# A change to a kernel

A Trainium2 kernel in raw Bass. Each change is traced through the code before it is run; then its result is given, and at the end why.

## The inputs

From the reference program:

~~~python
D_MODEL = 1024
BATCH = 1
SEQ = 256
DEPTH = 2
N_HEADS = 8
HEAD_DIM = 64
QK_WIDTH = 2 * N_HEADS * HEAD_DIM
V_WIDTH = N_HEADS * 2 * HEAD_DIM
Q_BLOCK = 128
ATTN_SCALE = HEAD_DIM ** -0.5
CONV_WIDTH = 31
D_FF = 3584
N_EXPERTS = 8
TOP_K = 2
PLE_DIM = 256
N_EVEN = (DEPTH + 1) // 2
N_ODD = DEPTH // 2
NORM_EPS = 1e-6
LN_EPS = 1e-5
kernel_name = 'hybrid_diffattn_conformer_moe_ple'
~~~

The reference program's inputs, by name, type and shape:

~~~text
x: float32 [1, 256, 1024]
p: float32 [2, 1, 256, 256]
mix_norm_g: float32 [2, 1024]
ffn_norm_g: float32 [2, 1024]
attn_w_qkv: float32 [1, 1024, 3072]
attn_w_o: float32 [1, 1024, 1024]
attn_g_q: float32 [1, 2, 64]
attn_g_k: float32 [1, 2, 64]
attn_lam_q1: float32 [1, 64]
attn_lam_k1: float32 [1, 64]
attn_lam_q2: float32 [1, 64]
attn_lam_k2: float32 [1, 64]
attn_g_sub: float32 [1, 128]
conv_w_pw1: float32 [1, 1024, 2048]
conv_b_pw1: float32 [1, 2048]
conv_w_dw: float32 [1, 31, 1024]
conv_b_dw: float32 [1, 1024]
conv_ln_g: float32 [1, 1024]
conv_ln_b: float32 [1, 1024]
conv_w_pw2: float32 [1, 1024, 1024]
conv_b_pw2: float32 [1, 1024]
ffn_w_gate: float32 [1, 1024, 3584]
ffn_w_up: float32 [1, 1024, 3584]
ffn_w_down: float32 [1, 3584, 1024]
moe_w_router: float32 [1, 1024, 8]
moe_b_router: float32 [1, 8]
moe_w_gate: float32 [1, 8, 1024, 3584]
moe_w_up: float32 [1, 8, 1024, 3584]
moe_w_down: float32 [1, 8, 3584, 1024]
ple_w_proj: float32 [2, 256, 1024]
ple_norm_g: float32 [2, 1024]
ple_gate_norm_g: float32 [2, 1024]
ple_w_gate: float32 [2, 1024, 1024]
~~~

## The kernel

This version passes the check below. Parts that the changes do not touch are left out, as marked.

~~~python
from contextlib import ExitStack
import concourse.bass as bass
from concourse import mybir
F32 = mybir.dt.float32
F32R = mybir.dt.float32r
I32 = mybir.dt.int32
ACT = mybir.ActivationFunctionType
ALU = mybir.AluOpType
AX = mybir.AxisListType.X
P = 128
CW = 512
UNIT = 2 * CW
# ... lines 13 to 15 left out
CG = 32
RING = 14
SPLIT = 4
def program(nc, x, p, mix_norm_g, ffn_norm_g, attn_w_qkv, attn_w_o, attn_g_q, attn_g_k,
# ... lines 20 to 24 left out
    _, S, D = x.shape
    T = S // P
    KT = D // P
    FF = ffn_w_gate.shape[2]
    STEPS = FF // CW
    NE = moe_w_router.shape[2]
# ... lines 31 to 35 left out
    LIGHT = P // 2
    HW = CW // 2
    GW = 2 * CW
    GROUPS = 4
    EXTRA = P // 4
    QW = HW // 2
    NQ = 4
# ... lines 43 to 45 left out
    NENT = 2 * NE
# ... lines 47 to 59 left out
    U_MOE = U_PROJ1 + 2
# ... lines 61 to 65 left out
    with ExitStack() as ctx:
        def sb(name, shape, dt=F32, to=ctx):
            return to.enter_context(nc.sbuf_tensor(name, shape, dt))
        def sem(name):
            return ctx.enter_context(nc.semaphore(name))
# ... lines 71 to 78 left out
        ident = sb("identity", [P, P])
# ... lines 80 to 91 left out
        xel, sgl, hTl, selTl = overlay(
# ... lines 93 to 95 left out
        hrow, = overlay(("h_rows", [P, T, D], F32))
# ... lines 97 to 101 left out
        xehi, xelo, rows_g, rows_x = overlay(("job_act_hi", [P, KT, P], F32R), ("job_act_lo", [P, KT, P], F32R),
# ... lines 103 to 106 left out
        sg, hid, hThi, hTlo, ysb, sel, selg, selT = overlay(
# ... lines 108 to 111 left out
        _, hTf, _, selgl, _, hidl, sell = overlay(
# ... lines 113 to 119 left out
        _, ylo, yhi, _, selT_r = overlay(
            ("before_expert_out_lo", [P, 3 * T * CW], F32), ("expert_out_lo", [P, D], F32R),
            ("expert_out_hi", [P, D], F32R), ("before_one_hot_T_r", [P, 2 * T * P], F32), ("one_hot_T_r", [P, S], F32R))
        xe = sg[:, 1, :].rearrange("p (k n) -> p k n", k=KT)
# ... lines 124 to 143 left out
        ps = ctx.enter_context(nc.psum_tensor("psum", [P, 8, CW], F32))
# ... lines 145 to 245 left out
        rows_ready = sem("gathered_rows_ready")
        rows_done = sem("gathered_rows_done")
        extra_rows_ready = sem("extra_rows_ready")
        extra_rows_done = sem("extra_rows_done")
        xe_ready = sem("gather_ready")
# ... lines 251 to 266 left out
        xe_done = sem("gather_done")
        selg_done = sem("one_hot_gated_done")
        xehi_done = sem("gather_hi_done")
        xelo_done = sem("gather_lo_done")
        selT_ready = sem("one_hot_T_ready")
        selT_done = sem("one_hot_T_done")
# ... lines 273 to 278 stand in the diff
        dve_seq = sem("dve_seq")
        act_seq = sem("act_seq")
        tile_done = sem("gate_tile_done")
        emb1_saved = sem("embedding_1_saved")
        emb1_in = sem("embedding_1_in")
# ... lines 284 to 290 left out
        def after(n, per, j):
            return n if j is None else j * per + n
# ... lines 293 to 297 left out
        DOWN = [24, 48, 72, 80]
        UNITS = [8, 8, 8, 4]
# ... lines 300 to 315 left out
            def add(self, ins):
                ins.then_inc(self.s, 1)
                self.n += 1
                return self.n
            def wait(self, n):
                self.eng.wait_ge(self.s, n)
            def step(self, ins):
                self.wait(self.add(ins))
        def raw(u):
            return ring[:, (u // 2) % RING, (u % 2) * UNIT:(u % 2 + 1) * UNIT]
# ... lines 326 to 333 left out
        def _(sp):
            def load(piece, src, j, kt=4):
                slot = piece % RING
                if piece >= RING:
                    sp.wait_ge(lo_done, after(2 * (piece - RING) + 2, JOB, j))
                dst = ring[:, slot, :].rearrange("p (t n) -> p t n", t=kt)
                sp.dma_start(dst, src).then_inc(piece_in[slot], 16)
# ... lines 341 to 344 left out
            def feed_forward(first, wg, wu, wd, j=None, proj=None):
                def rows(at, s):
# ... lines 347 to 377 left out
            def rows(at, wd, s, j):
# ... lines 379 to 392 left out
            def big_half(h, wg, wu, wd):
                first, j = U_MOE // 2, 1 + h
# ... lines 395 to 440 left out
            sp.wait_ge(rows_ready, after(2, 2, last))
# ... lines 442 to 451 left out
        def _(pool):
            pool.memset(ident[:, :], 0.0).then_inc(pool_seq, 1)
# ... lines 454 to 467 left out
            pool.dma_start(rbias[:, :], moe_b_router.broadcast_to([P, NE])).then_inc(late_in, 16)
            def embedding_inputs(i):
                pool.dma_start((pnat, pnat1)[i][:, :, :], p[i, 0].rearrange("(t p) d -> p t d", p=P)).then_inc(p_in, 16)
                if i:
                    pool.wait_ge(alo_done, 24)
                    pool.dma_start(ysb[:, :], ffn_norm_g[1:2, :].broadcast_to([P, D])).then_inc(g_in, 16)
# ... lines 474 to 484 left out
        def _(pe):
# ... lines 486 to 491 left out
            def linear_unit(u, i, banks, tiles, j=None, ah=ahi, al=alo):
                wait_unit(u, j)
                s = u % SPLIT
                for k in range(2):
                    kt = 2 * i + k
                    cols = slice(k * CW, (k + 1) * CW)
                    for t in range(tiles):
                        rows = slice(t * P, (t + 1) * P)
# ... lines 500 to 502 left out
            def linear_tiles(first, banks, j):
                for t in range(T):
                    rows = slice(t * P, (t + 1) * P)
# ... lines 506 to 517 left out
            def transpose_half(src, half, banks=4):
                for b in range(2):
                    bank = banks + 2 * half + b
# ... lines 521 to 595 left out
            pe.transpose(ps[:, 0, 0:NV], stage_v, ident[0:NV, 0:NV]).then_inc(vecsT_ready, 1)
# ... lines 597 to 600 left out
            for c in range(NQKV):
# ... lines 602 to 616 left out
                if c == 0:
# ... lines 618 to 620 left out
                    pe.transpose(ps[:, 6, P:2 * P], stage_t[1], ident[:, :]).then_inc(tapsT_ready, 1)
# ... lines 622 to 676 left out
            def p_part(u, j, k, t, banks):
                wait_unit(u + k, j)
                s = (u + k) % SPLIT
                for half in range(2):
                    rows, cols = slice(t * P, (t + 1) * P), slice(half * CW, (half + 1) * CW)
# ... lines 682 to 721 left out
            for c in range(4):
                pe.wait_ge(chunk_free, C_PW1 + c - 1)
                for i in range(4):
# ... lines 725 to 728 left out
                    for k in range(2):
                        kt = 2 * i + k
                        for b in range(4):
                            cols = slice(k * CW + b * P, k * CW + (b + 1) * P)
                            bank, at = 2 * (c % 2) + b // 2, (b % 2) * S
# ... lines 734 to 750 left out
            for ch in range(KT):
# ... lines 752 to 755 left out
                for k in range(TAPG):
                    for g in range(4):
                        rows = slice(g * CG, (g + 1) * CG)
# ... lines 759 to 771 left out
            for kt in range(KT):
# ... lines 773 to 775 left out
                for t in range(T):
                    rows = slice(t * P, (t + 1) * P)
                    for a in (ahi, alo):
                        last = pe.matmul(ps[:, 0, 2 * t * NE:2 * (t + 1) * NE], a[:, kt, rows], wr2[:, kt, :],
# ... lines 780 to 786 left out
            pe.matmul(ps[:, 1, 0:2 * NE], upper[:, :], m, start=True, stop=False, skip_group_check=True)
            pe.matmul(ps[:, 1, NE:2 * NE], ones[:, :], m[:, 0, :], start=False, stop=True,
                      skip_group_check=True).then_inc(cnt_ready, 1)
            for t in range(T):
                last = pe.matmul(ps[:, 3, 0:NE], ones[:, :], m[:, t, :], start=t == 0, stop=t == T - 1)
            last.then_inc(cnt_ready, 1)
            def gather_rows(slots, bank):
                if slots == LIGHT:
                    for t in range(T):
                        for half in range(2):
# ... lines 797 to 802 stand in the diff
                            last = pe.matmul(ps[:, bank + half, :], sel[:, t, :], hrow[:, t, half * CW:(half + 1) * CW],
                                             start=t == 0, stop=t == T - 1)
                        last.then_inc(rows_ready, 1)
            def gather_transpose(slots, bank, n, j):
                for half in range(1 if slots == LIGHT else 2):
                    pe.wait_ge(rows_done, after(n + (2 if slots == LIGHT else half + 1), 2, j))
                    for k in range(4):
                        last = pe.transpose(ps[:, bank + half, k * P:(k + 1) * P],
                                            rows_g[:, half, k * P:(k + 1) * P], ident[:, :])
                    last.then_inc(xe_ready, 2 if slots == LIGHT else 1)
            p_plain(1, 1).then_inc(lo_done, 2)
# ... lines 814 to 821 stand in the diff
                for t in range(T):
                    last = pe.transpose(ps[:, bank, t * P:(t + 1) * P], selg[:, t, :], ident[:, :])
                last.then_inc(selT_ready, 1)
            def next_rows(j, slots, bank=6):
                pe.wait_ge(selT_done, j + 1)
                pe.wait_ge(sel_done, j + 2)
                gather_rows(slots, bank)
            def full_scatter(half, t):
                tokens, cols = slice(t * P, (t + 1) * P), slice(half * CW, (half + 1) * CW)
                pe.matmul(ps[:, 2 + 2 * half + t, :], selT_r[:, tokens], yhi[:, cols], start=True, stop=False)
                pe.matmul(ps[:, 2 + 2 * half + t, :], selT_r[:, tokens], ylo[:, cols],
                          start=False, stop=True).then_inc(sc_ready, 1)
            def light_scatter(done, banks):
                pe.wait_ge(ylo_done, 2 * done + 2)
                for n in range(4):
                    t, rows = n // 2, slice(n % 2 * LIGHT, (n % 2 + 1) * LIGHT)
                    tokens = slice(t * P, (t + 1) * P)
# ... lines 839 to 848 stand in the diff
                    slot = (u // 2) % RING
                    pe.wait_ge(piece_in[slot],
# ... lines 851 to 872 stand in the diff
                            light_transpose(middle)
                        if s == 0 and unit == GATE[0] and i == 3 and pair is not None:
                            pe.wait_ge(scl_done, 4)
                            for half in range(2):
                                pe.wait_ge(ylo_done, 4 * pair + (half + 5))
                                for t in range(T):
                                    full_scatter(half, t)
# ... lines 880 to 893 stand in the diff
                pe.wait_ge(xe_done, j + 2)
                for s in range(GROUPS):
                    pe.wait_ge(gsilu_done, step(s))
                    if s == 2 and (last_job or between):
                        pe.wait_ge(selT_done, done + 1)
                    light_linear(GATE[s], s, 0, s - 1 if s else None)
                    if s == 0:
                        pe.wait_ge(sc_done, 4 * done + 4)
                    if s in (1, 2):
                        light_down(s - 1)
                    if s == 1:
                        if embedding:
                            pe.wait_ge(e_done, 2)
                        select_transpose(done, 2 if last_job else 6)
                    light_linear(UP[s], s, 1)
                if not (last_job or between):
# ... lines 910 to 912 left out
                if not (last_job or between):
                    gather_transpose(P, 6, 2, j)
                light_down(3)
                if between:
                    light_scatter(done, (1, 2, 3, 6))
                if last_job:
# ... lines 919 to 926 stand in the diff
                def wide_unit(u, hi, lo, banks, first, last):
                    wait_unit(u, j)
                    for half in range(2):
                        cols = slice(half * CW, (half + 1) * CW)
                        ins = three(ps[:, banks + half, :], hi, lo, whi[:, u % SPLIT, cols], wlo[:, u % SPLIT, cols],
                                    first, last)
                    ins.then_inc(unit_used, 1)
                def small_linear(unit, s, banks, middle=None):
                    for i in range(UNITS[s]):
                        if s < 3:
                            wide_unit(U_MOE + unit + i, xehi[:, i, :], xelo[:, i, :], banks, i == 0, i == KT - 1)
                        else:
                            linear_unit(U_MOE + unit + i, i, banks, 1, j, xehi, xelo)
                        if middle is not None and i == (3 if s < 3 else 0):
                            small_transpose(middle)
                        if s == 0 and unit == GATE[0] and i == 3:
                            light_scatter(j - 1, (4, 5, 3, 2))
# ... lines 944 to 949 left out
                def small_down(s):
                    pe.wait_ge(ghTlo_done, step(s + 1))
                    for kt in range(UNITS[s]):
# ... lines 953 to 955 left out
                        rows = slice(kt * P, (kt + 1) * P)
# ... lines 957 to 974 left out
            def big_half(h):
# ... lines 976 to 978 left out
                def wide_unit(unit, hi, lo, banks, first, last):
                    pe.wait_ge(big_lo_done, unit + 1)
                    s = (U_MOE + unit) % SPLIT
                    for half in range(2):
                        cols = slice(half * CW, (half + 1) * CW)
                        ins = three(ps[:, banks + half, :], hi, lo, whi[:, s, cols], wlo[:, s, cols], first, last)
                    ins.then_inc(unit_used, 1)
                def narrow_unit(unit, i, bank):
                    pe.wait_ge(big_lo_done, unit + 1)
# ... lines 988 to 1006 left out
                def extra_down(unit, s, kt):
                    pe.wait_ge(big_lo_done, unit + 1)
                    w = raw(U_MOE + unit)
                    per = UNITS[s] // NQ
# ... lines 1011 to 1045 left out
                def down_section(s):
                    pe.wait_ge(ghTlo_done, GROUPS + seen + s + 1)
                    def main(kt):
                        rows = slice(kt * P, (kt + 1) * P)
                        wide_unit(BDOWN[s] + kt, hThi_row[:, rows], hTlo_row[:, rows], 4,
# ... lines 1051 to 1055 left out
                def in_gate(s):
                    def behind(i):
                        if s == 0 and i == 0:
                            for t in range(T):
                                for q in range(NQ):
                                    ins = pe.matmul(ps[quarters[q], 7, 0:HW], sell[:, t, :],
                                                    hrow[:, t, q * HW:(q + 1) * HW], start=t == 0, stop=t == T - 1)
                            ins.then_inc(extra_rows_ready, 1)
                        if s == 0 and i == 2:
                            pe.wait_ge(extra_rows_done, 1)
                            for k in range(2):
                                ins = pe.transpose(ps[:, 7, k * P:(k + 1) * P], rows_x[:, k * P:(k + 1) * P], ident[:, :])
                            ins.then_inc(xel_ready, 1)
# ... lines 1069 to 1075 stand in the diff
                            pe.wait_ge(sc_done, 12)
                            pe.wait_ge(selg_done, 3)
                            pe.wait_ge(selgl_done, 1)
                            for t in range(T):
                                ins = pe.transpose(ps[:, 2, t * P:(t + 1) * P], selg[:, t, :], ident[:, :])
                            ins.then_inc(selT_ready, 1)
                            for t in range(T):
                                ins = pe.transpose(ps[:, 3, t * P:(t + 1) * P], selgl[:, t, :], ident[:, :])
# ... lines 1084 to 1101 left out
                for s in (one, two):
# ... lines 1103 to 1109 left out
                    linear_section(BUP[s], s, 2, HW, in_up(s))
                pe.wait_ge(sel_done, 3 + h)
                gather_rows(LIGHT, 1)
# ... lines 1113 to 1115 left out
                gather_transpose(LIGHT, 0, 2, 1 + h)
                down_section(two)
            def big_extra_scatter():
                pe.wait_ge(yl_done, 1)
                for half in range(2):
# ... lines 1121 to 1127 stand in the diff
            big_extra_scatter()
            pe.wait_ge(tab_done, 1)
            pairs, last = job_counts(pe)
            with pe.Fori(0, pairs) as i:
                light_job(2 * i + 3, pair=i)
                small_job(2 * i + 4)
            light_job(last, last_job=True, pair=pairs)
# ... lines 1135 to 1138 left out
        def _(act):
            def split_hi(u, j):
# ... lines 1141 to 1144 left out
                act.activation(whi[:, u % SPLIT, :], raw(u), ACT.Copy).then_inc(hi_done, 1)
            split = Splitter(split_hi)
            own = Order(act, act_seq)
            rows = [(V_MIX, mix_norm_g, 16), (V_FFN, ffn_norm_g, 16), (V_PLEG, ple_gate_norm_g, 16),
# ... lines 1149 to 1183 left out
            def qk_transposed(c):
                act.wait_ge(qkT_ready, c + 1)
                dst, gain = (qT, V_GQ) if c < 2 else (kT, V_GK)
# ... lines 1187 to 1191 left out
            for c in range(NQKV):
                q = U_QKV + 4 * c + 3
                pair = ps[:, 2 * (c % 2):2 * (c % 2) + 2, :]
                if c < 4:
# ... lines 1196 to 1199 left out
                    act.activation(xn[:, :, CW:D], pair, ACT.Square).then_inc(qk_sq, 1)
# ... lines 1201 to 1204 left out
                else:
                    split.to(q + 4)
                    act.wait_ge(unit_used, q + 1)
                    act.activation(v_sb[:, :, (c - 4) * CW:(c - 3) * CW], pair, ACT.Copy).then_inc(v_done, 1)
            act.activation(ident_r[:, :], ident[:, :], ACT.Copy)
            act.activation(mask_r[:, :], mask[:, :], ACT.Copy).then_inc(mask_r_done, 1)
            act.wait_ge(late_in, 16 * N_LATE)
            act.activation(wr2[:, :, 0:NE], wr[:, :, :], ACT.Copy).then_inc(wr_done, 1)
# ... lines 1213 to 1226 left out
            def head_out(h):
# ... lines 1228 to 1232 left out
                act.activation(xn[:, :, h * P:(h + 1) * P],
                               ps[:, 6 + h % 2, 0:S].rearrange("p (t n) -> p t n", t=T),
                               ACT.Copy).then_inc(o_done, 1)
            split.to(U_WO + 4)
            exps(0)
            for h in range(H):
# ... lines 1239 to 1243 left out
                act.activation(amixT[:, h % 2, :], ps[:, 4 + h % 2, 0:3 * P], ACT.Copy).then_inc(amT_done, 1)
# ... lines 1245 to 1250 left out
            def feed_forward(u0, n0, j, job):
                u = u0
                def hidden_hi(n):
                    act.wait_ge(hT_ready, after(n, STEPS, job))
                    act.activation(hThi[:, :, :], ps[:, 2:4, :], ACT.Copy).then_inc(hThi_done, 1)
# ... lines 1256 to 1282 left out
            act.activation(pThi[:, :, :], ps[:, 4, :].rearrange("p (k n) -> p k n", k=2),
                           ACT.Copy).then_inc(pThi_done, 1)
# ... lines 1285 to 1334 left out
            act.activation(xn[:, 1, S:2 * S], ps[:, 4, 0:S], ACT.Copy).then_inc(rbc_done, 1)
# ... lines 1336 to 1366 left out
            for b in range(KT):
# ... lines 1368 to 1370 left out
                if b % 2:
                    act.wait_ge(cs_done, b + 1)
                    act.activation(ahi[:, b - 1:b + 1, :], csq[:, b - 1:b + 1, :], ACT.Copy).then_inc(ahi_done, 1)
            split.to(U_PW2 + 6)
            act.wait_ge(pT_ready, 2)
            act.activation(pT1[:, :, :], ps[:, 7, :].rearrange("p (k n) -> p k n", k=2), ACT.Copy).then_inc(pThi_done, 1)
# ... lines 1377 to 1386 left out
            def gather_hi(n, j):
                for b in range(2):
                    act.wait_ge(xe_ready, after(n + b + 1, 2, j))
                    act.activation(xehi[:, 4 * b:4 * b + 4, :],
                                   ps[:, 6 + b, :].rearrange("p (k n) -> p k n", k=4),
                                   ACT.Copy).then_inc(xehi_done, 1)
            def rows_copy(slots, bank, n, j):
                if slots == LIGHT:
                    act.wait_ge(rows_ready, after(n + 2, 2, j))
                    act.activation(rows_g[:, 0, :], ps[:, bank, :], ACT.Copy).then_inc(rows_done, 2)
                else:
                    for half in range(2):
                        act.wait_ge(rows_ready, after(n + half + 1, 2, j))
                        act.activation(rows_g[:, half, :], ps[:, bank + half, :], ACT.Copy).then_inc(rows_done, 1)
            def gather_light(n, j, bank=7, last_alone=False):
                act.wait_ge(xe_ready, after(n + 2, 2, j))
# ... lines 1403 to 1429 stand in the diff
                    if s == 1:
                        act.wait_ge(selT_ready, done + 1)
                        act.activation((selT if last_job else selT_r)[:, :], ps[:, 2 if last_job else 6, 0:S],
                                       ACT.Copy).then_inc(selT_done, 1)
                if not (last_job or between):
                    rows_copy(P, 6, 2, j)
                hidden_T(3)
                if not (last_job or between):
                    gather_hi(2, j)
                if embedding:
                    act.wait_ge(emb1_saved, 16)
                if not last_job:
# ... lines 1442 to 1448 stand in the diff
                def step(n):
                    return after(GROUPS + n, GROUPS, j)
                def small_hi(s):
                    act.wait_ge(ghT_ready, step(s + 1))
                    n = UNITS[s] // 4
                    act.activation(hThi[:, 0:n, :], ps[:, 2:2 + n, :], ACT.Copy).then_inc(ghThi_done, 1)
                split.j, split.next = j, U_MOE + 4
                for s in range(GROUPS):
# ... lines 1457 to 1464 left out
                    if s == 1:
                        split.to(U_MOE + UP[1] + 3)
                        act.wait_ge(selT_ready, j + 1)
                        act.activation(selT_r[:, :], ps[:, 6, 0:S], ACT.Copy).then_inc(selT_done, 1)
# ... lines 1469 to 1475 left out
                for half in range(2):
                    act.activation(yhi[:, half * CW:(half + 1) * CW], ps[:, 4 + half, :],
                                   ACT.Copy).then_inc(y_done, 1)
            def big_half(h):
# ... lines 1480 to 1483 left out
                def small_hi(s):
                    act.wait_ge(ghT_ready, GROUPS + seen + s + 1)
                    n = UNITS[s] // 4
                    act.activation(hThi[:, 0:n, :], ps[:, 2:2 + n, :], ACT.Copy).then_inc(ghThi_done, 1)
                def extra_T(s):
                    act.wait_ge(lhT_ready, s + 1)
                    n = UNITS[s] // NQ
                    act.activation(hTl[:, 0:n, :], ps[:, 6, 0:n * P].rearrange("p (f n) -> p f n", f=n),
                                   ACT.Copy).then_inc(lhT_done, 1)
                for s in (one, two):
                    u, n = U_MOE + BGATE[s], UNITS[s]
                    if s == 0:
                        split.to(u + 5)
                        act.wait_ge(extra_rows_ready, 1)
                        act.activation(rows_x[:, :], ps[:, 7, 0:HW], ACT.Copy).then_inc(extra_rows_done, 1)
                        split.to(u + 7)
                        act.wait_ge(xel_ready, 1)
                        act.activation(xel[:, :, :].rearrange("p (q k) n -> p k q n", q=NQ),
                                       ps[:, 7, 0:KT * EXTRA].rearrange("p (k q n) -> p k q n", k=2, q=NQ),
                                       ACT.Copy).then_inc(xel_done, 1)
                    if s == 2:
                        split.to(u + 8)
                        act.wait_ge(selTl_ready, 1)
                        act.activation(selT_r[:, :], ps[:, 2, 0:S], ACT.Copy).then_inc(selT_done, 1)
                        act.activation(selTl[:, :], ps[:, 3, 0:S], ACT.Copy).then_inc(selTl_done, 1)
# ... lines 1509 to 1527 left out
                rows_copy(LIGHT, 1, 2, 1 + h)
                split.to(U_MOE + BDOWN[two] + 4)
                small_hi(two)
                extra_T(two)
# ... lines 1532 to 1538 stand in the diff
            act.wait_ge(unit_used, U_MOE + 3 * JOB)
            for half in range(2):
                act.activation(yhi[:, half * CW:(half + 1) * CW], ps[:, 4 + half, :],
                               ACT.Copy).then_inc(y_done, 1)
            act.wait_ge(tab_done, 1)
            pairs, last = job_counts(act)
            with act.Fori(0, pairs) as i:
                light_job(2 * i + 3)
                small_job(2 * i + 4)
            split.j = last
            light_job(last, last_job=True)
# ... lines 1550 to 1562 left out
        def _(dve):
            def split_lo(u, j):
                dve.wait_ge(hi_done, after(u + 1, JOB, j))
                dve.tensor_tensor(wlo[:, u % SPLIT, :], raw(u), whi[:, u % SPLIT, :].bitcast(F32),
                                  ALU.subtract).then_inc(lo_done, 1)
# ... lines 1568 to 1619 left out
            for c in range(NQKV):
                q = U_QKV + 4 * c + 3
                pair = ps[:, 2 * (c % 2):2 * (c % 2) + 2, :]
# ... lines 1623 to 1668 left out
            for h in range(H):
# ... lines 1670 to 1677 left out
                parts = (slice(0, P), slice(P, 3 * P))
# ... lines 1679 to 1715 left out
            def feed_forward(u0, n0, j, job):
# ... lines 1717 to 1728 left out
                def hidden_lo(n):
                    dve.wait_ge(hThi_done, after(n, STEPS, job))
                    dve.tensor_tensor(hTlo[:, :, :], ps[:, 2:4, :], hThi[:, :, :].bitcast(F32),
                                      ALU.subtract).then_inc(hTlo_done, 1)
# ... lines 1733 to 1748 left out
            dve.tensor_tensor(pTlo[:, :, :], ps[:, 4, :].rearrange("p (k n) -> p k n", k=2),
                              pThi[:, :, :].bitcast(F32), ALU.subtract).then_inc(pTlo_done, 1)
# ... lines 1751 to 1852 left out
            for b in range(4):
                pair = cy[:, 2 * b:2 * b + 2, :]
# ... lines 1855 to 1861 left out
            for b in range(4):
                dve.wait_ge(ahi_done, 20 + b + 1)
                dve.tensor_tensor(alo[:, 2 * b:2 * b + 2, :], csq[:, 2 * b:2 * b + 2, :],
                                  ahi[:, 2 * b:2 * b + 2, :].bitcast(F32), ALU.subtract).then_inc(alo_done, 1)
# ... lines 1866 to 1914 left out
            dve.tensor_tensor(small[:, 138:140], m12[:, 2:4], m12[:, 0:2], ALU.subtract).then_inc(r_step, 1)
# ... lines 1916 to 1925 left out
            own.step(dve.scalar_tensor_tensor(pos8, ps[:, 1, 0:2 * NE].rearrange("p (t e) -> p t e", t=T), FAR, pick,
                                              ALU.add, ALU.mult))
            own.step(dve.tensor_scalar(jpos[:, :, 0:1], pos8[:, :, 0:1], -FAR, None, ALU.add))
            def one_hot(col):
                for t in range(T):
                    ins = dve.tensor_scalar(sel[:, t, :], iota[:, :], jpos[:, t, col], None, ALU.is_equal)
                ins.then_inc(sel_done, 1)
            def one_hot_slots(col, slots):
                for t in range(T):
                    lanes = iota[:, 0:slots].unsqueeze(1).broadcast_to([P, P // slots, slots])
                    ins = dve.tensor_scalar(selg[:, t, :].rearrange("p (o n) -> p o n", n=slots), lanes,
                                            jpos[:, t, col], None, ALU.is_equal)
                ins.then_inc(selg_done, 1)
            def one_hot_gated(col, slots):
                for t in range(T):
                    lanes = iota[:, 0:slots].unsqueeze(1).broadcast_to([P, P // slots, slots])
                    ins = dve.tensor_scalar(selg[:, t, :].rearrange("p (o n) -> p o n", n=slots), lanes,
                                            jpos[:, t, col], jgate[:, t, col], ALU.is_equal, ALU.mult)
                ins.then_inc(selg_done, 1)
# ... lines 1945 to 1954 stand in the diff
            keymax, entries, over, pairs, need = (few[:, i:i + 1] for i in range(5))
            trow = piece(232, NCOL + 2)
            pos16, gate16 = ([piece(256 + 64 * i + 16 * t, NENT) for t in range(T)] for i in range(2))
            NJ = NCOL - 1
            grid = lambda i: piece(512 + i * 256, NJ * NENT).rearrange("p (c e) -> p c e", e=NENT)
# ... lines 1960 to 1977 stand in the diff
            own.step(dve.tensor_scalar(heavy, size, LIGHT + 0.5, None, ALU.is_gt))
            larger = piece(512, NENT * NENT).rearrange("p (e o) -> p e o", o=NENT)
            n = own.add(dve.tensor_tensor(larger, key16.unsqueeze(1).broadcast_to([P, NENT, NENT]),
                                          key16.unsqueeze(2).broadcast_to([P, NENT, NENT]), ALU.is_gt))
# ... lines 1982 to 1991 left out
            own.step(dve.tensor_scalar(alone, rank, pairs, 2.0, ALU.subtract, ALU.mult))
            own.step(dve.tensor_scalar(alone, alone, 2.0, None, ALU.add))
            own.step(dve.tensor_tensor(alone, alone, column, ALU.subtract))
# ... lines 1995 to 2027 left out
            def gather_lo(seen):
                for b in range(2):
                    dve.wait_ge(xehi_done, seen + (b + 1))
                    dve.tensor_tensor(xelo[:, 4 * b:4 * b + 4, :],
                                      ps[:, 6 + b, :].rearrange("p (k n) -> p k n", k=4),
                                      xehi[:, 4 * b:4 * b + 4, :].bitcast(F32),
                                      ALU.subtract).then_inc(xelo_done, 1)
# ... lines 2035 to 2037 left out
            def next_one_hot(j, col):
                dve.wait_ge(xe_ready, 2 * j + 2)
                one_hot(col)
            def scatter_add(j, banks, col, order=range(4)):
                for k in order:
                    half, t = (k % 2, k // 2) if banks[0] in (1, 4) else (k // 2, k % 2)
                    dve.wait_ge(sc_ready, 4 * j + k + 1)
# ... lines 2045 to 2053 stand in the diff
                    dve.wait_ge(y_done, 2 * done + (half + 1))
# ... lines 2055 to 2068 stand in the diff
                    dve.tensor_tensor(hid_row[:, 0:cols], sg_row[:, 0:cols], ps[:, 1, 0:cols],
                                      ALU.mult).then_inc(gh_done, 1)
                    if s == 2:
                        following()
                if gathered is not None:
                    gather_lo(gathered)
                if not between:
                    dve.wait_ge(lo_done, after(first + JOB, JOB, unit_job))
            def small_job(j):
                def step(n):
                    return after(GROUPS + n, GROUPS, j)
# ... lines 2080 to 2085 left out
                def small_lo(s):
                    n = UNITS[s] // 4
                    dve.wait_ge(ghThi_done, step(s + 1))
                    dve.tensor_tensor(hTlo[:, 0:n, :], ps[:, 2:2 + n, :], hThi[:, 0:n, :].bitcast(F32),
                                      ALU.subtract).then_inc(ghTlo_done, 1)
# ... lines 2091 to 2106 left out
            def split_big(u, j):
                dve.wait_ge(hi_done, U_MOE + JOB * j + u + 1)
                dve.tensor_tensor(wlo[:, (U_MOE + u) % SPLIT, :], raw(U_MOE + u),
                                  whi[:, (U_MOE + u) % SPLIT, :].bitcast(F32), ALU.subtract).then_inc(big_lo_done, 1)
            units = Splitter(split_big)
            def big_half(h):
# ... lines 2113 to 2128 left out
                def hidden_lo(s):
                    n = UNITS[s] // 4
                    dve.wait_ge(ghThi_done, GROUPS + seen + s + 1)
                    dve.tensor_tensor(hTlo[:, 0:n, :], ps[:, 2:2 + n, :], hThi[:, 0:n, :].bitcast(F32),
                                      ALU.subtract).then_inc(ghTlo_done, 1)
# ... lines 2134 to 2150 left out
            def big_extra_scatter():
# ... lines 2152 to 2154 left out
                for q in range(NQ):
                    rows = slice(q * EXTRA, (q + 1) * EXTRA)
                    ins = dve.tensor_copy(hid_row[rows, q * HW:(q + 1) * HW], ps[rows, 7, 0:HW])
# ... lines 2158 to 2163 left out
                    dve.tensor_tensor(cols, cols, ps[:, (2, 3, 6, 7)[k], :], ALU.add).then_inc(scl_done, 1)
            def first_following():
                next_one_hot(0, slice(2, 3))
                own.step(dve.tensor_scalar(extra_pos, jpos[:, :, 2], -float(P), None, ALU.add))
                for t in range(T):
# ... lines 2169 to 2178 stand in the diff
            scatter_add(0, (4, 5, 3, 2), slice(0, 1), range(2, 4))
            big_half(0)
            one_hot_slots(slice(1, 2), LIGHT)
            light_job(2, lambda: None, between=True)
            light_lo(1)
# ... lines 2184 to 2191 left out
            with dve.Fori(0, pairs) as i:
                j = 2 * i + 3
                one_hot_slots(bass.ds(j, 1), LIGHT)
                scatter_add(2 * i + 2, (2, 3, 4, 5), bass.ds(2 * i + 2, 1))
                light_job(j, lambda: next_one_hot(j, bass.ds(j + 1, 1)), 2 * i + 2)
# ... lines 2197 to 2208 left out
            for half in range(2):
                dve.wait_ge(sc_ready, 4 * last + (2 * half + 2))
# ... lines 2211 to 2245 left out
~~~

## The check

Each version is built for the chip and then run in the instruction-level simulator with its race detector on. The run must end, and the outputs must be finite and agree with the reference within bounds. A version can fail by a data race, a semaphore race, a deadlock, NaN or inf, wrong values, a read of memory that it has not written, or a refusal by the build. The simulator fills memory that was never written with NaN and refuses most reads of bytes that still belong to an earlier tile. The race detector takes semaphore waits and drains, with what follows from them, as order. Queue order serves between TensorE's matmuls and transposes, except in the row-tile case below; on another engine it does not order a compute instruction's write after an earlier compute instruction's read, whatever the distance. It also counts as data races, when nothing orders them, two engines on one PSUM bank and 32-partition quadrant, reads included; two matmuls from different row tiles of one tiling mode into one bank and quadrant; and two Pool instructions in which different Q7 cores both read or both write the same 16 partitions, the cores being counted from each operand's start partition. A wait on an engine's compute instruction covers its earlier compute instructions. Most reads of SBUF or PSUM bytes last written under another tensor's name are refused, padding included.

## Change 1, to the kernel above

~~~diff
--- before.py
+++ after.py
@@ -273,6 +273,7 @@
         ylo_done = sem("expert_out_lo_done")
         y_done = sem("y_done")
         sc_ready = sem("scatter_ready")
+        sc_first = sem("scatter_first_columns")
         sc_done = sem("scatter_added")
         scl_ready = sem("extra_scatter_ready")
         scl_done = sem("extra_scatter_added")
@@ -797,6 +798,12 @@
                             last = pe.matmul(ps[half * LIGHT:(half + 1) * LIGHT, bank, :], sel[:, t, 0:LIGHT],
                                              hrow[:, t, half * CW:(half + 1) * CW], start=t == 0, stop=t == T - 1)
                     last.then_inc(rows_ready, 2)
+                elif slots == EXTRA:
+                    for t in range(T):
+                        for q in range(NQ):
+                            last = pe.matmul(ps[q * EXTRA:(q + 1) * EXTRA, bank, 0:HW], sel[:, t, 0:EXTRA],
+                                             hrow[:, t, q * HW:(q + 1) * HW], start=t == 0, stop=t == T - 1)
+                    last.then_inc(rows_ready, 2)
                 else:
                     for half in range(2):
                         for t in range(T):
@@ -814,8 +821,11 @@
             pe.sem_inc(unit_used, 2)
             pe.wait_ge(hf_done, T)
             pe.wait_ge(sel_done, 1)
-            gather_rows(LIGHT, 2)
-            gather_transpose(LIGHT, 2, 0, None)
+            gather_rows(EXTRA, 2)
+            pe.wait_ge(rows_done, 2)
+            for k in range(2):
+                last = pe.transpose(ps[:, 2, k * P:(k + 1) * P], rows_x[:, k * P:(k + 1) * P], ident[:, :])
+            last.then_inc(xe_ready, 2)
             pe.sem_inc(ghT_ready, GROUPS)
             def select_transpose(j, bank=6):
                 pe.wait_ge(selg_done, j + 1)
@@ -839,10 +849,28 @@
                     pe.matmul(ps[:, banks[n], :], selT_r[rows, tokens], yhi[rows, 0:CW], start=True, stop=False)
                     pe.matmul(ps[:, banks[n], :], selT_r[rows, tokens], ylo[rows, 0:CW],
                               start=False, stop=True).then_inc(sc_ready, 1)
-            def light_job(j, last_job=False, pair=None, between=False, embedding=False):
+            def quarter_scatter(done, banks):
+                pe.wait_ge(ylo_done, 2 * done + 2)
+                for odd in range(2):
+                    if odd:
+                        pe.wait_ge(sc_first, 1)
+                    for t in range(T):
+                        for q in (odd, odd + 2):
+                            rows, tokens, cols = slice(q * EXTRA, (q + 1) * EXTRA), slice(t * P, (t + 1) * P), odd * HW
+                            dst = ps[:, banks[2 * t + q // 2], cols:cols + HW]
+                            pe.matmul(dst, selT_r[rows, tokens], yhi[rows, 0:HW], start=True, stop=False)
+                            ins = pe.matmul(dst, selT_r[rows, tokens], ylo[rows, 0:HW], start=False, stop=True)
+                            if odd:
+                                ins.then_inc(sc_ready, 1)
+                    if not odd:
+                        ins.then_inc(sc_first, 1)
+            def light_job(j, last_job=False, pair=None, between=False, embedding=False, slots=LIGHT):
                 first = U_MOE + (HALF if between else 0)
                 unit_job, done = (1, 1) if between else (j, j)
-                halves = [slice(half * LIGHT, (half + 1) * LIGHT) for half in range(2)]
+                tiles = [slice(at, at + slots) for at in range(0, P, slots)]
+                parts = len(tiles)
+                width = UNIT // parts
+                acts = xe if slots == LIGHT else xel
                 def step(n):
                     return GROUPS + BETWEEN + n if between else after(GROUPS + n, GROUPS, j)
                 def wait_raw(u):
@@ -851,22 +879,23 @@
                                after(16 * (u // 2 // RING + 1), 16 * (JOB // 2 // RING), unit_job))
                 def wide_unit(u, lhs, bank, first, last):
                     wait_raw(u)
-                    for half in range(2):
-                        ins = pe.matmul(ps[halves[half], bank, :], lhs, raw(u)[:, half * CW:(half + 1) * CW],
+                    for g, rows in enumerate(tiles):
+                        ins = pe.matmul(ps[rows, bank, 0:width], lhs, raw(u)[:, g * width:(g + 1) * width],
                                         start=first, stop=last)
                     ins.then_inc(lo_done, 1)
                 def narrow_unit(u, i, bank):
                     wait_raw(u)
                     for k in range(2):
-                        for half in range(2):
-                            at = k * CW + half * HW
-                            ins = pe.matmul(ps[halves[half], bank, 0:HW], xe[:, 2 * i + k, :], raw(u)[:, at:at + HW],
+                        for g, rows in enumerate(tiles):
+                            n = CW // parts
+                            at = k * CW + g * n
+                            ins = pe.matmul(ps[rows, bank, 0:n], acts[:, 2 * i + k, :], raw(u)[:, at:at + n],
                                             start=i + k == 0, stop=i == 3 and k == 1)
                     ins.then_inc(lo_done, 1)
                 def light_linear(unit, s, bank, middle=None):
                     for i in range(UNITS[s]):
                         if s < 3:
-                            wide_unit(first + unit + i, xe[:, i, :], bank, i == 0, i == KT - 1)
+                            wide_unit(first + unit + i, acts[:, i, :], bank, i == 0, i == KT - 1)
                         else:
                             narrow_unit(first + unit + i, i, bank)
                         if i == 1 and middle is not None:
@@ -880,14 +909,14 @@
                             pe.sem_inc(unit_used, JOB)
                 def light_transpose(s):
                     pe.wait_ge(gh_done, step(s + 1))
-                    for f in range(UNITS[s] // 2):
+                    for f in range(UNITS[s] // parts):
                         last = pe.transpose(ps[:, 2, f * P:(f + 1) * P], hid_row[:, row_tile(f, s)], ident[:, :])
                     last.then_inc(ghT_ready, 1)
                 def light_down(s):
                     pe.wait_ge(ghThi_done, step(s + 1))
-                    per = UNITS[s] // 2
+                    per = UNITS[s] // parts
                     for kt in range(UNITS[s]):
-                        wide_unit(first + DOWN[s] + kt, hTf[:, kt % per, halves[kt // per]], 3,
+                        wide_unit(first + DOWN[s] + kt, hTf[:, kt % per, tiles[kt // per]], 3,
                                   s == 0 and kt == 0, s == 3 and kt == UNITS[3] - 1)
                 if pair is None:
                     pe.sem_inc(unit_used, JOB)
@@ -919,8 +948,8 @@
                     pe.wait_ge(y_done, 2 * done + 2)
                     for n in range(4):
                         t, half = n % 2, n // 2
-                        pe.matmul(ps[:, n, :], selT[halves[half], t * P:(t + 1) * P],
-                                  ysb[halves[half], 0:CW], start=True, stop=True).then_inc(sc_ready, 1)
+                        pe.matmul(ps[:, n, :], selT[tiles[half], t * P:(t + 1) * P],
+                                  ysb[tiles[half], 0:CW], start=True, stop=True).then_inc(sc_ready, 1)
             def small_job(j):
                 def step(n):
                     return after(GROUPS + n, GROUPS, j)
@@ -1069,7 +1098,7 @@
                         if s == 0 and i == 3:
                             pe.wait_ge(xel_done, 1)
                         if s == 0 and i == 3:
-                            light_scatter(0, (4, 5, 3, 2))
+                            quarter_scatter(0, (4, 5, 3, 2))
                         if s == 0 and i == UNITS[s] - 1:
                             pe.wait_ge(sc_done, 8)
                         if s == 2 and i == 3:
@@ -1121,7 +1150,7 @@
                     for t in range(T):
                         pe.matmul(ps[:, (2, 3, 6, 7)[2 * half + t], :], selTl[:, t * P:(t + 1) * P],
                                   hid_row[:, half * CW:(half + 1) * CW], start=True, stop=True).then_inc(scl_ready, 1)
-            light_job(0, embedding=True)
+            light_job(0, embedding=True, slots=EXTRA)
             big_half(0)
             light_job(2, between=True)
             big_half(1)
@@ -1403,27 +1432,31 @@
                 act.activation(xe.rearrange("p (h k) n -> p k h n", h=2),
                                ps[:, bank, :].rearrange("p (k h n) -> p k h n", k=4, h=2),
                                ACT.Copy).then_inc(xe_done, 1 if last_alone else 2)
-            rows_copy(LIGHT, 2, 0, None)
-            gather_light(0, None, 2)
+            act.wait_ge(rows_ready, 2)
+            act.activation(rows_x[:, :], ps[:, 2, 0:HW], ACT.Copy).then_inc(rows_done, 2)
+            act.wait_ge(xe_ready, 2)
+            act.activation(xel[:, :, :].rearrange("p (q k) n -> p k q n", q=NQ),
+                           ps[:, 2, 0:KT * EXTRA].rearrange("p (k q n) -> p k q n", k=2, q=NQ),
+                           ACT.Copy).then_inc(xe_done, 2)
             act.wait_ge(lo_done, U_PROJ1 + 2)
             embed_root(4, emb1)
             act.sem_inc(gsilu_done, GROUPS)
             act.sem_inc(ghThi_done, GROUPS)
-            def light_job(j, last_job=False, between=False, embedding=False):
+            def light_job(j, last_job=False, between=False, embedding=False, slots=LIGHT):
                 first = U_MOE + (HALF if between else 0)
                 unit_job, done = (1, 1) if between else (j, j)
                 def step(n):
                     return GROUPS + BETWEEN + n if between else after(GROUPS + n, GROUPS, j)
                 def hidden_T(s):
                     act.wait_ge(ghT_ready, step(s + 1))
-                    n = UNITS[s] // 2
+                    n = UNITS[s] * slots // P
                     act.activation(hTf[:, 0:n, :], ps[:, 2, 0:n * P].rearrange("p (f n) -> p f n", f=n),
                                    ACT.Copy).then_inc(ghThi_done, 1)
                 act.sem_inc(hi_done, JOB)
                 for s in range(GROUPS):
                     if s:
                         hidden_T(s - 1)
-                    cols = UNITS[s] * HW // 4
+                    cols = UNITS[s] * slots
                     act.wait_ge(lo_done, after(first + GATE[s] + UNITS[s], JOB, unit_job))
                     act.wait_ge(gh_done, step(s))
                     act.activation(sg_row[:, 0:cols], ps[:, 0, 0:cols], ACT.Silu).then_inc(gsilu_done, 1)
@@ -1442,7 +1475,8 @@
                     split.j, split.next = (2, U_MOE + HALF) if between else (j + 1, U_MOE)
                     split.to(split.next + 2)
                 act.wait_ge(lo_done, after(first + JOB, JOB, unit_job))
-                act.activation((ysb if last_job else yhi)[:, 0:CW], ps[:, 3, :], ACT.Copy).then_inc(y_done, 2)
+                width = UNIT * slots // P
+                act.activation((ysb if last_job else yhi)[:, 0:width], ps[:, 3, 0:width], ACT.Copy).then_inc(y_done, 2)
                 if not last_job:
                     split.to(split.next + 2)
             def small_job(j):
@@ -1532,7 +1566,7 @@
                 gather_light(2, 1 + h, 0, last_alone=h == 1)
                 split.to(U_MOE + BDOWN[two] + UNITS[two])
                 act.wait_ge(big_lo_done, BDOWN[two] + UNITS[two])
-            light_job(0, embedding=True)
+            light_job(0, embedding=True, slots=EXTRA)
             big_half(0)
             light_job(2, between=True)
             big_half(1)
@@ -1945,10 +1979,10 @@
             one_hot(slice(0, 1))
             dve.tensor_copy(jgate[:, :, 0:1], gate8[:, :, 0:1])
             own.step(dve.tensor_scalar(pos8, pos8, -FAR, None, ALU.add))
-            one_hot_slots(slice(0, 1), LIGHT)
+            one_hot_slots(slice(0, 1), EXTRA)
             def piece(at, n):
                 return scratch[:, at:at + n]
-            count, key, top8, cap, first64 = (piece(8 * i, NE) for i in range(5))
+            count, key, top8, cap, first32 = (piece(8 * i, NE) for i in range(5))
             size, key16, rank, exist, column, expert16 = (piece(48 + 16 * i, NENT) for i in range(6))
             off16, heavy, late, alone = (piece(160 + 16 * i, NENT) for i in range(4))
             few = piece(224, 8)
@@ -1960,18 +1994,18 @@
             by_entry = lambda v: v.unsqueeze(1).broadcast_to([P, NJ, NENT])
             iota_e, iota16 = iota[:, 0:NE], iota[:, 0:NENT]
             dve.wait_ge(cnt_ready, 2)
-            dve.tensor_scalar(first64, iota_e, 0.0, float(LIGHT), ALU.is_equal, ALU.mult)
+            dve.tensor_scalar(first32, iota_e, 0.0, float(EXTRA), ALU.is_equal, ALU.mult)
             dve.tensor_copy(expert16[:, 0:NE], iota_e)
             own.step(dve.tensor_copy(expert16[:, NE:NENT], iota_e))
-            own.step(dve.tensor_tensor(count, ps[:, 3, 0:NE], first64, ALU.subtract))
+            own.step(dve.tensor_tensor(count, ps[:, 3, 0:NE], first32, ALU.subtract))
             own.step(dve.scalar_tensor_tensor(key, count, float(NE), iota_e, ALU.mult, ALU.add))
             own.step(dve.reduce_max(keymax, key, AX))
             own.step(dve.tensor_scalar(top8, key, keymax, None, ALU.is_equal))
             own.step(dve.tensor_scalar(cap, top8, float(EXTRA), float(P), ALU.mult, ALU.add))
             dve.scalar_tensor_tensor(size[:, 0:NE], top8, -1000.0, count, ALU.mult, ALU.add)
             n = own.add(dve.tensor_tensor(size[:, NE:NENT], count, cap, ALU.subtract))
-            dve.tensor_copy(off16[:, 0:NE], first64)
-            n = own.add(dve.tensor_tensor(off16[:, NE:NENT], first64, cap, ALU.add))
+            dve.tensor_copy(off16[:, 0:NE], first32)
+            n = own.add(dve.tensor_tensor(off16[:, NE:NENT], first32, cap, ALU.add))
             own.wait(n)
             dve.scalar_tensor_tensor(key16, size, float(NENT), iota16, ALU.mult, ALU.add)
             dve.tensor_scalar(exist, size, 0.5, None, ALU.is_gt)
@@ -2045,9 +2079,10 @@
                     cols = xres[:, t, half * CW:(half + 1) * CW]
                     dve.scalar_tensor_tensor(cols, ps[:, banks[k], :], jgate[:, t, col], cols,
                                              ALU.mult, ALU.add).then_inc(sc_done, 1)
-            def light_lo(done):
+            def light_lo(done, slots=LIGHT):
                 dve.wait_ge(y_done, 2 * done + 2)
-                dve.tensor_tensor(ylo[:, 0:CW], ps[:, 3, :], yhi[:, 0:CW].bitcast(F32),
+                width = UNIT * slots // P
+                dve.tensor_tensor(ylo[:, 0:width], ps[:, 3, 0:width], yhi[:, 0:width].bitcast(F32),
                                   ALU.subtract).then_inc(ylo_done, 2)
             def full_lo(done):
                 for half in range(2):
@@ -2055,14 +2090,14 @@
                     cols = slice(half * CW, (half + 1) * CW)
                     dve.tensor_tensor(ylo[:, cols], ps[:, 4 + half, :], yhi[:, cols].bitcast(F32),
                                       ALU.subtract).then_inc(ylo_done, 1)
-            def light_job(j, following, gathered=None, last_job=False, between=False):
+            def light_job(j, following, gathered=None, last_job=False, between=False, slots=LIGHT):
                 first = U_MOE + (HALF if between else 0)
                 unit_job = 1 if between else j
                 def step(n):
                     return GROUPS + BETWEEN + n if between else after(GROUPS + n, GROUPS, j)
                 dve.sem_inc(ghTlo_done, GROUPS)
                 for s in range(GROUPS):
-                    cols = UNITS[s] * HW // 4
+                    cols = UNITS[s] * slots
                     dve.wait_ge(gsilu_done, step(s + 1))
                     dve.wait_ge(lo_done, after(first + UP[s] + UNITS[s], JOB, unit_job))
                     dve.wait_ge(ghT_ready, step(s))
@@ -2169,10 +2204,10 @@
                     n = own.add(dve.tensor_scalar(sell[:, t, :], iota[:, 0:EXTRA], extra_pos[:, t:t + 1], None,
                                                   ALU.is_equal))
                 own.wait(n)
-            light_job(0, first_following, 0)
+            light_job(0, first_following, 0, slots=EXTRA)
             units.j = 1
             units.to(2)
-            light_lo(0)
+            light_lo(0, EXTRA)
             units.to(7)
             scatter_add(0, (4, 5, 3, 2), slice(0, 1), range(2))
             units.to(8)
~~~

### Trace

1. Hunks in order.
- New semaphore `sc_first`.
- `gather_rows` gains an EXTRA branch: four 32-partition column tiles of `ps[:, bank, 0:256]`, `rows_ready` +2.
- PE first gather: `gather_rows(EXTRA, 2)`, wait `rows_done` 2, two transposes of `rows_x` into bank 2, `xe_ready` +2.
- PE `quarter_scatter` (banks 4, 5, 3, 2; `sc_first`, `sc_ready`); `light_job` gains `slots`, `tiles`, `parts`, `width`, `acts` (`xel` for EXTRA).
- `wide_unit`, `narrow_unit`, `light_linear`: 4 tiles, width 256 or 128.
- `light_transpose`, `light_down`: `UNITS[s] // parts`; last-job scatter renames `halves` to `tiles`.
- `in_gate`: `light_scatter(0, ...)` becomes `quarter_scatter(0, ...)`; PE job 0 uses EXTRA.
- ACT: copies bank 2 into `rows_x`, then into `xel`; `hidden_T`, `cols`, `yhi` width scale with `slots`; job 0 uses EXTRA.
- DVE: `one_hot_slots(..., EXTRA)`, `first64` becomes `first32`, `light_lo` width, `cols`, job 0 and `light_lo(0, EXTRA)`.

2. Constants: LIGHT 64, EXTRA 32, HW 256, NQ 4, UNIT 1024, T 2, KT 8. For LIGHT: parts 2, width 512, `n = CW // parts` = 256 = HW, `cols = UNITS[s]*64` = `UNITS[s]*HW//4`. The LIGHT jobs compute what they did before. For EXTRA: width 256, narrow n 128, cols 256, 256, 256, 128, matching what wide and narrow units write; `hidden_T` n = 2, 2, 2, 1 equals `UNITS[s] // 4`.

3. Gather. Trip t=0 writes quadrants q=0..3 of bank 2 with `start=True`; t=1 accumulates. Do the four starts clear each other? The Trainium skill, PSUM page, says a first matmul clears only the quadrants it writes, so groups in different quadrants are independent. ACT waits `rows_ready` 2, writes all 128 partitions of `rows_x[:, 0:256]`; PE waits `rows_done` 2 before overwriting bank 2; ACT waits `xe_ready` 2 before reading `ps[:, 2, 0:256]`, fully written by k=0,1. Counts of `rows_ready`, `rows_done`, `xe_ready`, `xe_done` remain 2 each. Partition q*32+slot holds feature q*256+c; after the transpose, column (k, q, n) goes to `xel` index q*2+k, feature chunk (q*256+k*128)/128. Correct.

4. Overlays. `rows_x` shares an overlay with `xehi`, `xelo`, `rows_g`, and `xel` with `sgl`, `hTl`, `selTl`; the storage behind them (lines 93 to 105) is left out. Both are now written earlier than before. `rows_x` is written at the point where `rows_g` used to be, and the later `xehi` writes in `gather_hi(2, j)` follow `xe_ready` 3 and 4, from PE transposes issued after the transposes that read `rows_x`. Whether `xel` aliases something live here (for instance the operands of `p_plain(1, 1)`, issued after the `xe_ready` increment) is not decidable from the printed lines. The rewrite of `xel` in `big_half` waits `xel_ready`, a PE increment after all job 0 reads, so that write is ordered.

5. Job 0 down projection. `light_transpose` f=0,1 transposes `hid_row[:, row_tile(f, s)]`; `row_tile` is left out. After the transpose, `hTf[:, f, tiles[g]]` holds hidden chunk g*2+f. In `light_down`, per = 2: kt=0 gives f 0, tile 0; kt=3 gives f 1, tile 1, chunk 3; kt=7 gives f 1, tile 3, chunk 7. For s=3, per = 1, kt 0..3 picks tile kt, chunk kt. Output lands in bank 3, quadrant g, columns 0:256 = features g*256 on. ACT and DVE read only `0:width` = 0:256 of bank 3; `yhi`, `ylo` columns 256:512 are never read by `quarter_scatter`, which uses `0:HW`.

6. Scatter layout. `one_hot_slots(slice(0, 1), EXTRA)` repeats 32 lanes four times, so `selT_r` rows q*32.. are the one-hot for each quarter. Index `2*t + q//2`: odd=0 gives t0 q0 to bank 4, t0 q2 to bank 5, t1 q0 to bank 3, t1 q2 to bank 2, columns 0:256; odd=1 gives q1, q3 to the same banks, columns 256:512. `scatter_add` with `banks[0]` = 4 takes half = k%2, t = k//2: bank 5 is t0, half 1, features 512 to 1023 = q2 then q3. It matches. Does the `start=True` of odd=1 destroy odd=0? It clears bits only, and the odd=0 group has both of its matmuls issued earlier, so the data stays.

7. Row tiles in one bank. Bank 4 is written from row tile 0 (q0) and then row tile 32 (q1), one tiling mode, all quadrants; the same holds for 64 and 96 in bank 5, and for banks 3 and 2. Queue order does not count here. The guard is `ins.then_inc(sc_first, 1)` on the last odd=0 matmul (t1, q2, `ylo`) and `pe.wait_ge(sc_first, 1)` before the first odd=1 matmul. That instruction is of row tile 64, but a wait on an engine's compute instruction covers its earlier compute instructions, and the Trainium skill, TensorE page, states matmuls start and end in program order even when tiled. All eight odd=0 matmuls precede all odd=1 matmuls. Inside one pass, q and q+2 go to different banks, and t0 and t1 of one row tile differ in bank too.

8. Is `sc_first` met by a stale increment? The call sits under `s == 0 and i == 3` in `in_gate`; the literal `0` for `done` and `sc_done` 8 tie s == 0 to one `big_half`, outside any `Fori`. One increment, one wait. `sc_ready` gets four increments at odd=1 in order banks 4, 5, 3, 2, so k+1 matches `banks[k]`; the total stays 4 and later thresholds hold.

9. Readers against writers. DVE reads bank 4 at `sc_ready` 1 while PE writes banks 5, 3, 2 only: no shared bank. Bank 3 is overwritten after `pe.wait_ge(ylo_done, 2)`, which follows DVE's read and, through `y_done`, ACT's. Does the PE self-wait block? `sc_first` depends only on PE's own earlier matmuls, which need nothing further.

10. Routing. `first32` is 32 for expert 0; `count` subtracts it and `off16` starts there, so expert 0's remaining tokens form ordinary entries. A count below 32 for expert 0 gives a negative size, removed by `exist`, as a count below 64 was. Up to one more entry may exist; the column table (lines 1982 to 2027) and `NCOL` are left out, so capacity is not checked here. Operands: 32-partition f32r slices at starts 0, 32, 64, 96, outputs at quadrant starts, all legal tile positions per the tiling rule of step 7's page.

11. Weighing. No printed line gives a certain fault. The riskiest new access is the odd=1 write from row tile 32 or 96 into a bank just written from row tile 0 or 64; `pe.wait_ge(sc_first, 1)` closes it. What remains open lies in unprinted lines: the storage under the early `xel` write, `row_tile`, and the job table. The forecast is a pass.

Verdict before the run: it passes the check (chance of passing: 66 in 100).

### Result

The version passed the check. It also gave the right result on a Trainium2 chip.

## Why change 1 passed

A near version failed with a data race:

~~~text
PsumBankConflict: PSUM bank conflict (core 0): PE WRITE(psum) and the earlier PE WRITE(psum) both use PSUM bank 4, partitions 0-31, and nothing orders them: the earlier instruction is PE instruction #3036 and engine PE is only synchronized with PE instructions through #3028. PSUM collision: two Tensor Engine matmuls from different row tiles (stationary operands at SBUF partitions 0 and 32, tiling mode 32x128) write the same PSUM bank quadrant (partitions 0-127 and 0-127) without ordering. The PE array runs different row tiles of one tiling mode concurrently; on trn2 this is NRT error 1004 (PSUM_COLLISION) at 4 or more fp32 columns per matmul and silently wrong sums at 1-2 columns.
[cut]
~~~

From that version to this one:

~~~diff
--- before.py
+++ after.py
@@ -274,4 +274,5 @@
         y_done = sem("y_done")
         sc_ready = sem("scatter_ready")
+        sc_first = sem("scatter_first_columns")
         sc_done = sem("scatter_added")
         scl_ready = sem("extra_scatter_ready")
@@ -851,12 +852,17 @@
             def quarter_scatter(done, banks):
                 pe.wait_ge(ylo_done, 2 * done + 2)
-                for t in range(T):
-                    for q in range(NQ):
-                        rows, tokens, cols = slice(q * EXTRA, (q + 1) * EXTRA), slice(t * P, (t + 1) * P), q % 2 * HW
-                        dst = ps[:, banks[2 * t + q // 2], cols:cols + HW]
-                        pe.matmul(dst, selT_r[rows, tokens], yhi[rows, 0:HW], start=True, stop=False)
-                        ins = pe.matmul(dst, selT_r[rows, tokens], ylo[rows, 0:HW], start=False, stop=True)
-                        if q % 2:
-                            ins.then_inc(sc_ready, 1)
+                for odd in range(2):
+                    if odd:
+                        pe.wait_ge(sc_first, 1)
+                    for t in range(T):
+                        for q in (odd, odd + 2):
+                            rows, tokens, cols = slice(q * EXTRA, (q + 1) * EXTRA), slice(t * P, (t + 1) * P), odd * HW
+                            dst = ps[:, banks[2 * t + q // 2], cols:cols + HW]
+                            pe.matmul(dst, selT_r[rows, tokens], yhi[rows, 0:HW], start=True, stop=False)
+                            ins = pe.matmul(dst, selT_r[rows, tokens], ylo[rows, 0:HW], start=False, stop=True)
+                            if odd:
+                                ins.then_inc(sc_ready, 1)
+                    if not odd:
+                        ins.then_inc(sc_first, 1)
             def light_job(j, last_job=False, pair=None, between=False, embedding=False, slots=LIGHT):
                 first = U_MOE + (HALF if between else 0)
~~~

The risk is in `quarter_scatter`. Its stationary operand `selT_r[rows, tokens]` starts at partition `q * EXTRA`, which is 0, 32, 64 or 96, so there are four row tiles. The bank index `2 * t + q // 2` sends two of them into each bank: for t=0, q=0 and q=1 both write all 128 partitions of bank 4, at columns 0:256 and 256:512.

The check's rule, repeated in the message, is that queue order does not order matmuls from different row tiles of one tiling mode into one bank and quadrant. The Trainium skill, PSUM page, agrees with the message: error 1004 at 4 or more fp32 columns, and these matmuls write 256. Disjoint columns do not help.

The near version ran `for q in range(NQ)` back to back. The message names bank 4 with operands at partitions 0 and 32, which is q=0 then q=1 at t=0. That version on a chip: not run.

This version issues q=0 and q=2 first, into different banks, and puts `ins.then_inc(sc_first, 1)` on the eighth matmul. `pe.wait_ge(sc_first, 1)` holds q=1 and q=3 until then, and a wait on that instruction covers the seven before it.

The earlier `light_scatter` needed no such wait, because each n wrote its own `banks[n]`.

The trace in hindsight. Step 7 decided it: it found row tiles 0 and 32 sharing bank 4 and closed the pair on `pe.wait_ge(sc_first, 1)`.

Step 4 is false in "`p_plain(1, 1)`, issued after the `xe_ready` increment". `p_plain(1, 1).then_inc(lo_done, 2)` stands before `gather_rows(EXTRA, 2)`, so ACT's `wait_ge(xe_ready, 2)` covers it before `xel` is written.

Steps 4, 5, 8 and 10 rested on left-out lines: the overlay storage, `row_tile`, `one, two`, and the job table. The pass settles the overlay, `row_tile` and single-call doubts. Table capacity is settled only for the routing of the inputs that were run.

To carry over. When a change narrows the contraction slices so that matmuls whose operands start at different 32-partition offsets land in one PSUM bank and quadrant, list bank against row tile for every trip. Where the row tiles are of one tiling mode, each shared bank needs a wait or an explicit drain between the row tiles, even on the same TensorE queue and at disjoint columns.
